# A change to a kernel

A Trainium2 kernel in Tile. Each change is traced through the code before it is run; then its result is given, and at the end why.

## The inputs

From the reference program:

~~~python
D_MODEL = 1024
BATCH = 1
SEQ = 1024
DEPTH = 2
D_INNER = 2 * D_MODEL
D_MLSTM = D_INNER // 2
D_RET = D_INNER - D_MLSTM
N_HEADS_MLSTM = 4
N_HEADS_RET = 4
HD_M = D_MLSTM // N_HEADS_MLSTM
HD_R = D_RET // N_HEADS_RET
CONV_K = 4
CHUNK = 64
EPS = 1e-6
ROPE_BASE = 10000.0
D_IN_PROJ = 5 * D_MLSTM + 2 * N_HEADS_MLSTM + 4 * D_RET
kernel_name = 'hybrid_mlstm_retention_parallel_heads'
_drawn_inputs = setup_inputs
def setup_inputs(seed: int = 0) -> dict:
    key = jax.random.key(seed)
    ks = jax.random.split(key, 16)
    f32 = jnp.float32
    x = jax.random.normal(ks[0], (BATCH, SEQ, D_MODEL), f32)
    c = jax.random.normal(ks[1], (BATCH, D_MODEL), f32)
    offset = jax.random.randint(ks[2], (BATCH, 1), 0, 4096, dtype=jnp.int32)
    positions = offset + jnp.arange(SEQ, dtype=jnp.int32)[None, :]
    w_ada = jax.random.normal(ks[3], (DEPTH, D_MODEL, 3 * D_MODEL), f32) * (0.5 * D_MODEL ** -0.5)
    b_ada = jax.random.normal(ks[4], (DEPTH, 3 * D_MODEL), f32) * 0.02
    norm_g = 1.0 + 0.02 * jax.random.normal(ks[5], (DEPTH, D_MODEL), f32)
    w_in = jax.random.normal(ks[6], (DEPTH, D_MODEL, D_IN_PROJ), f32) * (D_MODEL ** -0.5)
    conv_w = jax.random.normal(ks[7], (DEPTH, CONV_K, 2 * D_MLSTM), f32) * (CONV_K ** -0.5)
    conv_b = jax.random.normal(ks[8], (DEPTH, 2 * D_MLSTM), f32) * 0.02
    b_igate = jax.random.normal(ks[9], (DEPTH, N_HEADS_MLSTM), f32) * 0.1
    b_fgate = (jnp.linspace(3.0, 6.0, N_HEADS_MLSTM, dtype=f32)[None, :]
               + 0.1 * jax.random.normal(ks[10], (DEPTH, N_HEADS_MLSTM), f32))
    gn_m = 1.0 + 0.02 * jax.random.normal(ks[11], (DEPTH, D_MLSTM), f32)
    gn_r = 1.0 + 0.02 * jax.random.normal(ks[12], (DEPTH, D_RET), f32)
    w_out = jax.random.normal(ks[13], (DEPTH, D_INNER, D_MODEL), f32) * (D_INNER ** -0.5)
    final_g = 1.0 + 0.02 * jax.random.normal(ks[14], (D_MODEL,), f32)
    return {'x': x, 'c': c, 'positions': positions, 'w_ada': w_ada, 'b_ada': b_ada,
            'norm_g': norm_g, 'w_in': w_in, 'conv_w': conv_w, 'conv_b': conv_b,
            'b_igate': b_igate, 'b_fgate': b_fgate, 'gn_m': gn_m, 'gn_r': gn_r,
            'w_out': w_out, 'final_g': final_g}
def setup_inputs(seed=0):
    import zlib
    import numpy as np
    out = dict(_drawn_inputs(seed))
    spreads = {}
    factors = {'norm_g': 6.316,
     'conv_b': 64.0,
     'b_igate': 200.0,
     'gn_m': 22.254,
     'gn_r': 8.0,
     'final_g': 24.489}
    for name, (base, spread) in spreads.items():
        noise = np.random.default_rng([zlib.crc32(name.encode()), seed]).standard_normal(out[name].shape)
        drawn = base * np.exp(spread * noise) if base else spread * noise
        out[name] = __import__('jax').numpy.asarray(drawn.astype(out[name].dtype))
    for name, factor in factors.items():
        out[name] = (out[name] * factor).astype(out[name].dtype)
    return out
~~~

## The kernel

This version passes the check below. Parts that the changes do not touch are left out, as marked.

~~~python
import math
from contextlib import ExitStack
import numpy as np
import concourse.bass as bass
import concourse.tile as tile
from concourse import mybir
from concourse.masks import make_identity
from concourse._compat import with_exitstack
F32 = mybir.dt.float32
F32R = mybir.dt.float32r
I32 = mybir.dt.int32
AF = mybir.ActivationFunctionType
ALU = mybir.AluOpType
PSUM = bass.MemoryType.PSUM
DRAM = bass.MemoryType.DRAM
P = 128
D = 1024
T = 1024
DEPTH = 2
HD = 256
NH = 4
KT = D // P
HALF = 512
CH = 256
NCH = T // CH
EPS = 1e-6
OFF_MQ, OFF_MK, OFF_MV, OFF_MO, OFF_MZ, OFF_I = 0, 1024, 2048, 3072, 4096, 5120
OFF_RQ, OFF_RK, OFF_RV, OFF_RZ = 5128, 6152, 7176, 8200
MAG_Q = 1.5 * 2.0 ** 17
MAG_I = 1.5 * 2.0 ** 23
BIG = 1e30
GAMMA = [1.0 - 2.0 ** (-5.0 - h) for h in range(NH)]
C_FREQ = 0
C_GS = 1
C_EPS = 9
N_CONST = 17
def shape_constants():
    c = np.zeros((P, N_CONST), np.float32)
    step = np.arange(128, dtype=np.float32) * (np.float32(1.0) / np.float32(127.0))
    c[:, C_FREQ] = np.float32(1.0) / (10000.0 ** step.astype(np.float64)).astype(np.float32)
    p = np.arange(P, dtype=np.float64)
    for h in range(NH):
        for tt in range(2):
            c[:, C_GS + 2 * h + tt] = GAMMA[h] ** (-(p + 128 * tt))
            c[:, C_EPS + 2 * h + tt] = EPS * 256.0 * GAMMA[h] ** (-2.0 * (p + 128 * tt))
    return c
def two_pi_split():
    c = 1.0 / (2.0 * math.pi)
    def top(v):
        m, e = math.frexp(v)
        return math.ldexp(round(m * 4096.0) / 4096.0, e)
    c1 = top(c)
    c2 = top(c - c1)
    return c1, c2, float(np.float32(c - c1 - c2))
@with_exitstack
def tile_hybrid_trunk(ctx, tc, x, c, positions, w_ada, b_ada, norm_g, w_in, conv_w, conv_b,
                      b_igate, b_fgate, gn_m, gn_r, w_out, final_g, consts, out):
    nc = tc.nc
    V, A, G, PE, Q = nc.vector, nc.scalar, nc.gpsimd, nc.tensor, nc.sync
    x = x[0]
    out = out[0]
    cst = ctx.enter_context(tc.tile_pool(name="cst", bufs=1))
    big = ctx.enter_context(tc.tile_pool(name="big", bufs=59))
    wrk = ctx.enter_context(tc.tile_pool(name="wrk", bufs=2))
    dpool = ctx.enter_context(tc.tile_pool(name="dram", bufs=1, space=DRAM))
    pp = ctx.enter_context(tc.tile_pool(name="pp", bufs=4, space=PSUM))
    pa = ctx.enter_context(tc.tile_pool(name="pa", bufs=4, space=PSUM))
    uid = [0]
    def nm(s):
        uid[0] += 1
        return f"{s}_{uid[0]}"
    def bt(dt=F32, n=512):
        return big.tile([P, n], dt, tag="b", name=nm("b"))
    def wt(tag, n, bufs, dt=F32):
        return wrk.tile([P, n], dt, tag=tag, bufs=bufs, name=nm(tag))
    def ps_a():
        return pa.tile([P, 512], F32, tag="a", name=nm("pa"))
    def ps_p():
        return pp.tile([P, 512], F32, tag="p", name=nm("pp"))
    def f(ap):
        return ap.bitcast(F32)
    clock = [0]
    pending = []
    def launch(gen, delay=0):
        uid[0] += 1
        pending.append([clock[0] + delay, uid[0], gen])
    def tick():
        clock[0] += 1
        while True:
            due = [p for p in pending if p[0] <= clock[0]]
            if not due:
                return
            p = min(due, key=lambda q: (q[0], q[1]))
            try:
                p[0] = clock[0] + next(p[2])
            except StopIteration:
                pending.remove(p)
    def drain():
        while pending:
            tick()
    def run_units(gen):
        for _ in gen:
            tick()
    def mm3(o, lt, rt, start, stop):
        PE.matmul(o, lt[0], rt[0], start=start, stop=False)
        PE.matmul(o, lt[0], rt[1], start=False, stop=False)
        PE.matmul(o, lt[1], rt[0], start=False, stop=stop)
    ident = cst.tile([P, P], F32, tag="ident", name="ident")
    make_identity(nc, ident)
    ones = cst.tile([P, P], F32, tag="ones", name="ones")
    V.memset(ones, 1.0)
    mhalf = cst.tile([P, 4], F32, tag="mhalf", name="mhalf")
    V.memset(mhalf, -0.5)
    rmask = cst.tile([P, 384], F32, tag="rmask", name="rmask")
# ... lines 115 to 117 left out
    kc = cst.tile([P, N_CONST], F32, tag="kc", name="kc")
    Q.dma_start(kc, consts)
    xdr = [dpool.tile([P, D], F32, name=f"xdr{i}") for i in range(8)]
    ndr = [[[dpool.tile([8, 32, HALF], F32, name=f"ndr{l}_{h}_{i}") for i in range(2)] for h in range(8)]
           for l in range(DEPTH)]
    gdr = [[[[dpool.tile([P, HALF], F32, name=f"gdr{l}_{h}_{m}_{i}") for i in range(2)] for m in range(2)]
            for h in range(8)] for l in range(DEPTH)]
    kdr = [[[dpool.tile([HD, HALF], F32, name=f"kdr{l}_{h}_{i}") for i in range(2)] for h in range(8)]
           for l in range(DEPTH)]
    mdr = [dpool.tile([NH, T], F32, name=f"mdr{l}") for l in range(DEPTH)]
    cols = [None, None]
    gsh = [cst.tile([P, 2, KT], F32, tag=f"gsh{l}", name=f"gsh{l}") for l in range(DEPTH)]
    def load_cols_raw(l, q):
        rows = wt("rows", P, 2)
        q.dma_start(rows[0:8, :], norm_g[l].rearrange("(r c) -> r c", c=P))
        q.dma_start(rows[8:24, :], conv_b[l].rearrange("(r c) -> r c", c=P))
        q.dma_start(rows[24:88, :], conv_w[l].rearrange("t (r c) -> (t r) c", c=P))
        q.dma_start(rows[88:96, :], gn_m[l].rearrange("(r c) -> r c", c=P))
        q.dma_start(rows[96:104, :], gn_r[l].rearrange("(r c) -> r c", c=P))
        q.dma_start(rows[104:128, :], b_ada[l].rearrange("(r c) -> r c", c=P))
        bg = cst.tile([P, 1], F32, tag=f"bg{l}", name=f"bg{l}")
        q.dma_start(bg[0:4, :], b_fgate[l].unsqueeze(1))
        q.dma_start(bg[32:36, :], b_igate[l].unsqueeze(1))
        return rows, bg
    def load_cols(l, rb):
        rows, bg = rb
        pt = ps_a()
        PE.transpose(pt[:, 0:P], rows, ident)
        cl = cst.tile([P, P], F32, tag=f"cols{l}", name=f"cols{l}")
        V.tensor_copy(cl, pt[:, 0:P])
        V.tensor_scalar(cl[:, 88:96], cl[:, 88:96], 0.25, None, ALU.mult)
        V.tensor_scalar(cl[:, 96:104], cl[:, 96:104], 0.5, None, ALU.mult)
        cols[l] = (cl, bg)
    def gn_col(l, h, ct):
        return cols[l][0][:, 88 + 2 * h + ct:89 + 2 * h + ct]
    cact = cst.tile([P, KT], F32, tag="cact", name="cact")
    cth = cst.tile([P, KT], F32, tag="cth", name="cth")
    def load_cact(crow):
        pt = ps_a()
        PE.transpose(pt[:, 0:8], crow[0:8, :], ident[0:8, 0:8])
        A.activation(cth, pt[:, 0:8], AF.Tanh, scale=0.5)
        V.scalar_tensor_tensor(cact, cth, 1.0, pt[:, 0:8], ALU.add, ALU.mult)
        V.tensor_scalar(cact, cact, 0.5, None, ALU.mult)
    def finish_gsh(l, k, n, psh, psc):
        cl = cols[l][0]
        V.tensor_tensor(gsh[l][:, 1, k:k + n], psh, cl[:, 104 + k:104 + k + n], ALU.add)
        t1 = wt("sm1", 4, 2)[:, 0:n]
        V.scalar_tensor_tensor(t1, psc, 1.0, cl[:, 112 + k:112 + k + n], ALU.add, ALU.add)
        V.tensor_tensor(gsh[l][:, 0, k:k + n], t1, cl[:, k:k + n], ALU.mult)
    def ada_load(l, g):
        raws = []
        for part in range(4):
            for which in range(2):
                raw = bt().rearrange("p (a b) -> p a b", a=2)
                Q.dma_start(raw, w_ada[l, part * 256:(part + 1) * 256, which * D + g * 256:which * D + (g + 1) * 256]
                            .rearrange("(a p) b -> p a b", p=P))
                raws.append(raw)
        return raws
    def ada_products(raws, g, pad):
        for part in range(4):
            for which in range(2):
                for a in range(2):
                    for i in range(2):
                        o = g * 32 + (which * 2 + i) * 8 + part * 2 + a
                        PE.matmul(pad[:, o:o + 1], raws[part * 2 + which][:, a, i * P:(i + 1) * P],
                                  cact[:, part * 2 + a:part * 2 + a + 1], start=True, stop=True)
    def ada_finish(g, pad):
        t4 = wt("sm4", 4, 2)
        V.tensor_reduce(t4, pad[:, g * 32:(g + 1) * 32].rearrange("p (c k) -> p c k", k=8), mybir.AxisListType.X,
                        ALU.add)
        finish_gsh(0, 2 * g, 2, t4[:, 0:2], t4[:, 2:4])
# ... lines 189 to 203 left out
    def ada_columns_later(l):
        for half in range(2):
            accs = []
            for which in range(2):
                yield from ada_rows(l, which * D + half * 512, accs)
            pt = ps_a()
            for which in range(2):
                for i in range(4):
                    PE.matmul(pt[:, which * 4 + i:which * 4 + i + 1], accs[which][:, i * P:(i + 1) * P], ones[:, 0:1],
                              start=True, stop=True)
            finish_gsh(l, half * 4, 4, pt[:, 0:4], pt[:, 4:8])
            yield 1
    def gate_rows(l, res):
        for half in range(2):
# ... lines 218 to 228 left out
    def norm_scale(xt, sst, act_rows=()):
        for tt in range(4):
            for cc in range(2):
                if tt in act_rows:
                    A.activation(xt[tt][cc], xt[tt][cc], AF.Copy, scale=sst[tt])
                else:
                    V.tensor_scalar(xt[tt][cc], xt[tt][cc], sst[tt], None, ALU.mult)
    def norm_transpose(xt, k):
        pt = ps_a()
        for tt in range(4):
            PE.transpose(pt[:, tt * P:(tt + 1) * P], xt[tt][k // 4][:, (k % 4) * P:(k % 4 + 1) * P], ident)
        return pt
    def norm_split(l, pt, hT, half, k, on_act=False):
        hf = wt("acc", 512, 4)
        if on_act:
            A.activation(hf, pt, AF.Identity, scale=gsh[l][:, 0, k:k + 1], bias=gsh[l][:, 1, k:k + 1])
        else:
            V.tensor_scalar(hf, pt, gsh[l][:, 0, k:k + 1], gsh[l][:, 1, k:k + 1], ALU.mult, ALU.add)
        hH, hL = bt(F32R), bt(F32R)
        A.copy(hH, hf)
        G.tensor_tensor(hL, hf, f(hH), ALU.subtract)
        hT[k][half] = (hH, hL)
    def load_w_raw(src, c0, n):
        kk = 512 // n
        raws = []
        for p in range(KT // kk):
            raw = wt("raw", 512, 3)
            Q.dma_start(raw.rearrange("p (a b) -> p a b", a=kk),
                        src[p * kk * P:(p + 1) * kk * P, c0:c0 + n].rearrange("(a p) b -> p a b", p=P))
            raws.append(raw)
            yield raw
    def split_w(raw, n):
        wH, wL = wt("wH", 512, 5, F32R), wt("wL", 512, 5, F32R)
        split_to((wH, wL), raw)
        return [(wH[:, a * n:(a + 1) * n], wL[:, a * n:(a + 1) * n]) for a in range(512 // n)]
    def load_w(src, c0, n):
        res = []
        for raw in load_w_raw(src, c0, n):
            res += split_w(raw, n)
        return res
    def half_block(pt, w, hT, half, k0, k1):
        for k in range(k0, k1):
            mm3(pt, w[k], hT[k][half], k == 0, k == KT - 1)
    def proj_units(w, hT, evac):
        for half in range(2):
            pt = ps_p()
            for k0 in (0, 4):
                half_block(pt, w, hT, half, k0, k0 + 4)
                if k0:
                    evac(half, pt)
                yield
    rdr = [[dpool.tile([P, HALF], F32, name=f"rdr{i}{j}") for i in range(2)] for j in range(2)]
# ... lines 281 to 349 left out
        for half in range(2):
# ... lines 351 to 355 left out
    def gate_chain(l, pgs, gt):
        bg = cols[l][1]
        COL = wt("COL", 8 * 16, 1)
# ... lines 359 to 361 left out
        for half in range(2):
# ... lines 363 to 371 left out
        for half in range(2):
# ... lines 373 to 376 left out
        for half in range(2):
# ... lines 378 to 388 left out
            V.tensor_tensor(lir[0:4], lir[0:4], liq[0:4], ALU.subtract)
            T4, uh, mx = bt(), bt(), bt()
            G.memset(T4, 0.0)
            V.tensor_tensor(uh[0:4], liq[0:4], bq[0:4], ALU.subtract)
            V.tensor_copy(T4[0:4], uh[0:4])
            V.tensor_tensor(T4[32:36], lir[0:4], br[0:4], ALU.subtract)
            V.tensor_tensor_scan(mx[0:4], on4[0:4], uh[0:4], prev.get("mx", 0.0), ALU.mult, ALU.max)
            Q.dma_start(mdr[l][:, half * HALF:(half + 1) * HALF], mx[0:4])
            V.tensor_copy(T4[64:68], mx[0:4])
            V.tensor_tensor(uh[0:4], bq[0:4], mx[0:4], ALU.add)
            V.tensor_tensor(T4[96:100], uh[0:4], br[0:4], ALU.add)
            prev = {"bq": bq[0:4, 511:512], "br": br[0:4, 511:512], "mx": mx[0:4, 511:512]}
            T4s.append(T4)
        yield 12
        for half in range(2):
            T4 = T4s[half]
            pt = ps_a()
            for i in range(4):
                PE.transpose(pt[:, i * P:(i + 1) * P], T4[:, i * P:(i + 1) * P], ident)
            V.tensor_copy(C4[:, half * 4:(half + 1) * 4],
                          pt.rearrange("p (t k h) -> p t k h", t=4, k=4)[:, :, :, 0:4])
        ME = wt("ME", 16, 1)
# ... lines 411 to 436 left out
    def z_evac(res, m, store=None):
        def evac(half, pz):
            th = wt("th", 512, 5)
            A.activation(th, pz, AF.Tanh, scale=0.5)
            g = wt("g", 512, 4)
            V.scalar_tensor_tensor(g, th, 1.0, pz, ALU.add, ALU.mult)
            res[m][half] = g
            if store is not None:
                Q.dma_start(store[m][half], g)
        return evac
    def o_evac(res, m, store):
        def evac(half, po):
            th = wt("th", 512, 5)
            A.activation(th, po, AF.Tanh, scale=0.5)
            V.scalar_tensor_tensor(res[m][half], th, 1.0, res[m][half], ALU.add, ALU.mult)
            Q.dma_start(store[m][half], res[m][half])
        return evac
    def zcol(hg, m):
        return (OFF_MZ if hg < 4 else OFF_RZ) + (hg % 4) * HD + m * P
    def ocol(hg, m):
        return OFF_MO + hg * HD + m * P
    def gate_path(l, hg, hT, res, m0=0, m1=2):
        for m in range(m0, m1):
            w = load_w(w_in[l], zcol(hg, m), P)
            yield from proj_units(w, hT, z_evac(res, m, None if hg < 4 else gdr[l][hg]))
            if hg < 4:
                w = load_w(w_in[l], ocol(hg, m), P)
                yield from proj_units(w, hT, o_evac(res, m, gdr[l][hg]))
# ... lines 465 to 467 left out
        for half in range(2):
# ... lines 469 to 498 left out
    def v0_splits(gt, vraw, vs):
        for j in range(NCH):
            vs.append(v_split(0, gt, vraw[j], j))
            yield 1
    def split_to(dst, src, eng=G):
        A.copy(dst[0], src)
        eng.tensor_tensor(dst[1], src, f(dst[0]), ALU.subtract)
    def q_split(src, res, half):
        for jj in range(2):
            q2 = bt(F32R)
            split_to((q2[:, 0:CH], q2[:, CH:2 * CH]), src[:, jj * CH:(jj + 1) * CH])
            res[half * 2 + jj] = q2
# ... lines 511 to 514 left out
        A.activation(acc, pt, AF.Identity, bias=cl[:, 8 + ct:9 + ct], scale=cl[:, 72 + ct:73 + ct])
# ... lines 516 to 523 left out
        A.activation(th, acc, AF.Tanh, scale=0.5)
        V.scalar_tensor_tensor(acc, th, 1.0, acc, ALU.add, ALU.mult)
        return acc
    def k_store(src, l, hg, m, half):
        zt = wt("th", 512, 5)
        n = HALF - half * CH
        a = n // P
        V.transpose(zt[:, 0:n].rearrange("p (b a c) -> p a b c", a=a, c=32),
                    src[:, 0:n].rearrange("p (a b c) -> p a b c", a=a, c=32))
        Q.dma_start(kdr[l][hg][half][m * P:(m + 1) * P, 0:n], zt[:, 0:n])
    def k_rows(l, hg, j, kt, gt):
        h, ml = hg % 4, hg < 4
        half = j // 2
# ... lines 537 to 562 left out
            def evac(half, pt):
                acc = conv_silu(l, hg, which, m, half, pt, halo)
                if not which:
                    q_split(acc, res[m], half)
                    return
                t2 = (bt(F32R), bt(F32R))
                split_to(t2, acc)
                res[m][half] = t2
                k_store(acc, l, hg, m, half)
                if m:
                    for j in ((0, 1), (2,))[half]:
                        launch(k_rows(l, hg, j, kt, gt), 1)
# ... lines 575 to 578 left out
        def evac0(half, p0):
            s, u = wt("acc", 512, 4), wt("acc", 512, 4)
            V.tensor_tensor(s, p0, cosT[half], ALU.mult)
            V.tensor_tensor(u, p0, sinT[half], ALU.mult)
            su.append((s, u))
# ... lines 584 to 605 left out
    def load_rotary(rot):
        for which in range(2):
            for i in range(2):
                t = wt("dm", 512, 2) if which == 0 else wt("nd", 516, 1) if i == 0 else wt("kw", 512, 1)
                Q.dma_start(t[:, 0:HALF], rdr[which][i])
                rot[which].append(t[:, 0:HALF])
    def attention(l, hg, gt, qT, kT, kt, vs, gp, rot):
        h, ml = hg % 4, hg < 4
        W = HD + 2 if ml else HD
# ... lines 615 to 709 left out
                q = wt("qd", 2, 2)
                V.scalar_tensor_tensor(q, den, -1.0, den, ALU.mult, ALU.max)
                V.tensor_tensor(q, q, gt["em3"][:, h, 2 * j:2 * j + 2], ALU.max)
                V.reciprocal(q, q)
                V.tensor_tensor(va, mv3[:, :, 1], q, ALU.mult)
                V.tensor_tensor(va, va, q, ALU.mult)
                V.tensor_scalar(va, va, EPS, None, ALU.add)
                G.tensor_tensor(rs, va, mhalf[:, 0:2], ALU.pow)
                V.tensor_tensor(rs, rs, q, ALU.mult)
            else:
                V.tensor_tensor(va, mv3[:, :, 1], kc[:, C_EPS + 2 * h:C_EPS + 2 * h + 2], ALU.add)
                G.tensor_tensor(rs, va, mhalf[:, 0:2], ALU.pow)
            nmu = wt("nmu", 2, 2)
            V.scalar_tensor_tensor(nmu, mv3[:, :, 0], -1.0, rs, ALU.mult, ALU.mult)
            n3 = wt("n", 512, 1).rearrange("p (a b) -> p a b", a=2)
            for tt in range(2):
                A.activation(n3[:, tt, :], src[tt], AF.Identity, scale=rs[:, tt:tt + 1], bias=nmu[:, tt:tt + 1])
            nrm[j] = n3
        def finish(j):
            half = j // 2
            if j % 2 == 0:
                st["z"] = wt("zt", 1024, 1)
            z5 = st["z"].rearrange("p (b t c) -> p t b c", b=8, c=32)[:, 2 * (j % 2):2 * (j % 2) + 2]
            V.transpose(z5, nrm[j].rearrange("p a (b c) -> p a b c", c=32))
            if j % 2 == 0:
                return
            for tb in range(4):
                last = Q.dma_start(ndr[l][hg][half][:, :, tb * P:(tb + 1) * P].rearrange("b j t -> j b t"),
                                   st["z"][tb * 32:(tb + 1) * 32, :].rearrange("p (b t) -> p b t", b=8))
            if hg == 3 and j == NCH - 1:
                with tc.issue_after(last.ins):
                    load_rotary(rot)
        scores(0)
        yield 1
        scores(1)
        yield 1
        for j in range(NCH):
            values(j)
            yield 1
            if j < NCH - 1:
                update(j)
            yield 1
            if j + 2 < NCH:
                scores(j + 2)
            if hg != 3:
                yield 1
            finish(j)
            yield 1
    class OutLoads:
        def __init__(self, l):
            self.l, self.yT, self.ready = l, [None] * 16, []
            self.todo = [(half, cc, k) for half in range(2) for cc in range(2) for k in range(16)]
        def stage(self, n=1):
            for half, cc, k in self.todo[:n]:
                raw = wt("raw", 512, 3)
                Q.dma_start(raw, w_out[self.l, k * P:(k + 1) * P, cc * 512:(cc + 1) * 512])
                wH, wL = wt("wH", 512, 5, F32R), wt("wL", 512, 5, F32R)
                split_to((wH, wL), raw, G)
                if cc == 0:
                    hg, ct = k // 2, k % 2
                    yr, gr = wt("g", 512, 4), wt("g", 512, 4)
                    Q.dma_start(yr, ndr[self.l][hg][half].rearrange("b j t -> (b j) t")[ct * P:(ct + 1) * P])
                    Q.dma_start(gr, gdr[self.l][hg][ct][half])
                    g4 = gr.rearrange("p (a b c) -> p a b c", a=4, c=32)
                    V.tensor_tensor(g4, yr.rearrange("p (b a c) -> p a b c", a=4, c=32), g4, ALU.mult)
                    y2 = (bt(F32R), bt(F32R))
                    gn = gn_col(self.l, hg, ct)
                    A.activation(y2[0], gr, AF.Copy, scale=gn)
                    V.scalar_tensor_tensor(y2[1], gr, gn, f(y2[0]), ALU.mult, ALU.subtract)
                    self.yT[k] = y2
                self.ready.append((self.yT[k], (wH, wL)))
            del self.todo[:n]
        def take(self):
            self.stage()
            return self.ready.pop(0)
    def out_units(l, half, cc, loads, gb, xnew, ss, done=None):
        banks = [ps_a() if cc else ps_p() for _ in range(4)]
        def product(k, piece, tt):
            (yH, yL), w = piece
            ts = slice(tt * P, (tt + 1) * P)
            mm3(banks[tt], (yH[:, ts], yL[:, ts]), w, k == 0, k == 15)
        together = 12 if done else 16
        for k in range(together):
            piece = loads.take()
            for tt in range(4):
                product(k, piece, tt)
            yield
        if not done:
            out_evac(l, half, cc, banks, gb, xnew, ss, range(4))
        else:
            pieces = [loads.take() for _ in range(together, 16)]
            for tt in range(4):
                for k in range(together, 16):
                    product(k, pieces[k - together], tt)
                out_evac(l, half, cc, banks, gb, xnew, ss, (tt,))
                done((tt,))
                yield
    def out_evac(l, half, cc, banks, gb, xnew, ss, rows):
        for tt in rows:
            row = half * 4 + tt
            xr = bt()
            srcx = x[row * P:(row + 1) * P] if l == 0 else xdr[row]
            Q.dma_start(xr, srcx[:, cc * 512:(cc + 1) * 512])
            tmp = wt("th", 512, 5)
            V.tensor_tensor(tmp, banks[tt], gb[cc], ALU.mult)
            V.tensor_tensor(xr, xr, tmp, ALU.add)
            if l < DEPTH - 1:
                Q.dma_start(xdr[row][:, cc * 512:(cc + 1) * 512], xr)
            A.activation(tmp, xr, AF.Square, accum_out=ss[:, tt, cc:cc + 1])
            xnew[tt][cc] = xr
    def new_ss():
        return cst.tile([P, 8], F32, tag="ss", bufs=2, name=nm("ss")).rearrange("p (a b) -> p a b", a=4)
    def row_rstd(ss, tag, rows=(0, 1, 2, 3)):
        n = len(rows)
        s = cst.tile([P, 4], F32, tag=tag, bufs=2, name=nm("s"))[:, 0:n]
        V.tensor_tensor(s, ss[:, rows[0]:rows[-1] + 1, 0], ss[:, rows[0]:rows[-1] + 1, 1], ALU.add)
        rs = cst.tile([P, 4], F32, tag=tag + "r", bufs=2, name=nm("rs"))
        V.tensor_scalar(s, s, 1.0 / D, EPS, ALU.mult, ALU.add)
        G.tensor_tensor(rs[:, 0:n], s, mhalf[:, 0:n], ALU.pow)
        return [rs[:, tt:tt + 1] for tt in range(n)]
    def norm_later(l, xt, ss, hT, half):
        sst = row_rstd(ss, "nrm")
        norm_scale(xt, sst)
        yield 4
        for k in range(KT):
            norm_split(l, norm_transpose(xt, k), hT, half, k)
            yield 1
    def final_rows(xn, ss, half, fg, rows):
        sst = row_rstd(ss, "nrm", rows)
        for tt in rows:
            V.tensor_tensor(xn[tt][1], xn[tt][1], fg[1], ALU.mult)
        for tt, rs in zip(rows, sst):
            row = half * 4 + tt
            for cc in range(2):
                if cc:
                    V.tensor_scalar(xn[tt][cc], xn[tt][cc], rs, None, ALU.mult)
                else:
                    A.activation(xn[tt][cc], xn[tt][cc], AF.Copy, scale=rs)
                Q.dma_start(out[row * P:(row + 1) * P, cc * 512:(cc + 1) * 512], xn[tt][cc])
    manual = ctx.enter_context(tc.manual_schedule(engines={mybir.EngineType.PE}))
    startup = tc.manual_schedule()
    startup.__enter__()
    hT = [[None, None] for _ in range(KT)]
    def load_x(half):
        xt = [[bt() for _ in range(2)] for _ in range(4)]
        for tt in range(4):
            row = half * 4 + tt
            for cc in range(2):
                Q.dma_start(xt[tt][cc], x[row * P:(row + 1) * P, cc * 512:(cc + 1) * 512])
        return xt
    def squares(xt, ss, tts):
        for tt in tts:
            for cc in range(2):
                o = wt("th", 512, 5)
                if tt % 2:
                    V.scalar_tensor_tensor(o, xt[tt][cc], 1.0, xt[tt][cc], ALU.mult, ALU.mult,
                                           accum_out=ss[:, tt, cc:cc + 1])
                else:
                    A.activation(o, xt[tt][cc], AF.Square, accum_out=ss[:, tt, cc:cc + 1])
    def w_raw(col, p):
        raw = bt()
        Q.dma_start(raw.rearrange("p (a b) -> p a b", a=4),
                    w_in[0, p * 512:(p + 1) * 512, col:col + P].rearrange("(a p) b -> p a b", p=P))
        return raw
    xss = [new_ss(), new_ss()]
    crow = wt("rows", P, 2)
    Q.dma_start(crow[0:8, :], c[0].rearrange("(r c) -> r c", c=P))
    xts = [load_x(0)]
    crb = load_cols_raw(0, A)
    araw = [ada_load(0, 0)]
    rz, ro = [w_raw(zcol(0, 0), 0)], [w_raw(ocol(0, 0), 0)]
    araw.append(ada_load(0, 1))
    xts.append(load_x(1))
    araw.append(ada_load(0, 2))
    rz.append(w_raw(zcol(0, 0), 1))
    ro.append(w_raw(ocol(0, 0), 1))
    araw.append(ada_load(0, 3))
    rz1 = [w_raw(zcol(0, 1), p) for p in range(2)]
    load_cact(crow)
    squares(xts[0], xss[0], range(4))
    load_cols(0, crb)
    norm_scale(xts[0], row_rstd(xss[0], "nrm"), (0, 2))
    pad = ps_a()
    ada_products(araw[0], 0, pad)
    ada_finish(0, pad)
    wz, wo = split_w(rz[0], P), split_w(ro[0], P)
    for l in range(DEPTH):
        gt = {}
        gp = [[None, None], [None, None]]
        if l > 0:
            wz, wo = load_w(w_in[l], zcol(0, 0), P), load_w(w_in[l], ocol(0, 0), P)
        pgs = []
        pzo = [[None, None], [None, None]]
        def first(half, k):
            if k == 0:
                pzo[0][half], pzo[1][half] = ps_p(), ps_p()
            half_block(pzo[0][half], wz, hT, half, k, k + 1)
            half_block(pzo[1][half], wo, hT, half, k, k + 1)
        if l == 0:
            seq = [(half, k) for g in range(2) for half in range(2) for k in range(4 * g, 4 * g + 4)]
            for i in range(len(seq) + 2):
                if i < len(seq):
                    half, k = seq[i]
                    pt = norm_transpose(xts[half], k)
                if i >= 2:
                    first(*seq[i - 2])
                if i in (2, 6, 10):
                    g = (i + 2) // 4
                    ada_products(araw[g], g, pad)
                    ada_finish(g, pad)
                if i < len(seq):
                    norm_split(0, pt, hT, half, k)
                if i == 2:
                    squares(xts[1], xss[1], range(4))
                    norm_scale(xts[1], row_rstd(xss[1], "nrm"), (0, 2))
                if i == 6:
                    wz += split_w(rz[1], P)
                    wo += split_w(ro[1], P)
            wz1 = split_w(rz1[0], P)
            startup.__exit__(None, None, None)
            wz1 += split_w(rz1[1], P)
            load_cols(1, load_cols_raw(1, Q))
        else:
            for half in range(2):
                for k in range(KT):
                    first(half, k)
                    tick()
                if half == 0:
                    drain()
        for half in range(2):
            z_evac(gp, 0)(half, pzo[0][half])
            o_evac(gp, 0, gdr[l][0])(half, pzo[1][half])
        if l > 0:
            wz1 = load_w(w_in[l], zcol(0, 1), P)
        run_units(proj_units(wz1, hT, z_evac(gp, 1)))
        vraw = []
        run_units(v0_units(l, load_v0(l), hT, vraw, pgs))
        launch(gate_chain(l, pgs, gt))
        run_units(proj_units(load_w(w_in[l], ocol(0, 1), P), hT, o_evac(gp, 1, gdr[l][0])))
        gb = []
        for hg in range(8):
            ml = hg < 4
            if hg == 0:
                rot = [[], []]
            if hg > 0:
                gp = [[None, None], [None, None]]
                run_units(gate_path(l, hg, hT, gp, 0, 1 if hg == 7 else 2))
            vs = []
            kt = [None] * NCH
            kT = [[None, None], [None, None]]
            qT = [[None] * NCH, [None] * NCH]
            if hg == 4:
                run_units(v_path(l, hg, hT, gt, vs))
            for which, res in ((0, qT), (1, kT)):
                if hg == 0 and which:
                    launch(v0_splits(gt, vraw, vs), 2)
                if ml:
                    run_units(qk_ml(l, hg, which, hT, gt, kt, res))
                else:
                    run_units(qk_ret(l, hg % 4, which, hT, kt, res, *rot))
            if hg not in (0, 4):
                run_units(v_path(l, hg, hT, gt, vs))
            launch(attention(l, hg, gt, qT, kT, kt, vs, gp, rot), 2 if hg == 0 else 0)
            if hg == 7:
                loads = OutLoads(l)
                loads.stage(1)
                run_units(gate_path(l, hg, hT, gp, 1))
                loads.stage(1)
            if hg == 0 and l == 0:
                launch(rotary_tables(), 22)
            if hg == 5:
                launch(gate_rows(l, gb))
            if hg == 2 and l + 1 < DEPTH:
                launch(ada_columns_later(l + 1))
        nhT = [[None, None] for _ in range(KT)]
        if l == DEPTH - 1:
            fg = []
            for cc in range(2):
                t = bt()
                Q.dma_start(t, final_g[cc * 512:(cc + 1) * 512].unsqueeze(0).to_broadcast([P, 512]))
                fg.append(t)
        for half in range(2):
            xn = [[None, None] for _ in range(4)]
            ss = new_ss()
            run_units(out_units(l, half, 0, loads, gb, xn, ss))
            if l < DEPTH - 1:
                run_units(out_units(l, half, 1, loads, gb, xn, ss))
                launch(norm_later(l + 1, xn, ss, nhT, half))
            else:
                for tt in range(4):
                    V.tensor_tensor(xn[tt][0], xn[tt][0], fg[0], ALU.mult)
                if half == 0:
                    run_units(out_units(l, half, 1, loads, gb, xn, ss))
                    final_rows(xn, ss, half, fg, range(4))
                else:
                    run_units(out_units(l, half, 1, loads, gb, xn, ss, lambda rows: final_rows(xn, ss, 1, fg, rows)))
        hT = nhT
_INS = ['x', 'c', 'positions', 'w_ada', 'b_ada', 'norm_g', 'w_in', 'conv_w', 'conv_b', 'b_igate', 'b_fgate',
        'gn_m', 'gn_r', 'w_out', 'final_g']
_OUTS = [((1, T, D), 'float32')]
def kernel(**inputs):
    import numpy as _np
    import concourse.bacc as _bacc
    from concourse.bass_utils import run_bass_kernel_spmd as _run
    nc = _bacc.Bacc("TRN2", target_bir_lowering=False, num_devices=1)
    arrays, args = {}, []
    for name in _INS:
        a = _np.ascontiguousarray(inputs[name])
        arrays[f"in_{name}_dram"] = a
        args.append(nc.dram_tensor(f"in_{name}_dram", a.shape, mybir.dt.from_np(a.dtype), kind="ExternalInput").ap())
    a = shape_constants()
    arrays["in_consts_dram"] = a
    args.append(nc.dram_tensor("in_consts_dram", a.shape, mybir.dt.from_np(a.dtype), kind="ExternalInput").ap())
    for i, (shape, dtype) in enumerate(_OUTS):
        dt = mybir.dt.from_np(_np.dtype(dtype))
        args.append(nc.dram_tensor(f"out_{i}_dram", shape, dt, kind="ExternalOutput").ap())
    with tile.TileContext(nc) as tc:
        tile_hybrid_trunk(tc, *args)
    r = _run(nc, [arrays], core_ids=[0])
    got = tuple(r.results[0][f"out_{i}_dram"] for i in range(len(_OUTS)))
    return got[0]
~~~

## The check

Each version is built for the chip and then run in the instruction-level simulator with its race detector on. The run must end, and the outputs must be finite and agree with the reference within bounds. A version can fail by a data race, a semaphore race, a deadlock, NaN or inf, wrong values, a read of memory that it has not written, or a refusal by the build. The simulator fills memory that was never written with NaN and refuses most reads of bytes that still belong to an earlier tile. Tile gives a tile its slot at its first write; tiles of one tag take their slots in the order in which the code first writes them, while other ready work may be reordered; a deadlock over slots is found when the kernel is built.

## Change 1, to the kernel above

~~~diff
--- before.py
+++ after.py
@@ -907,22 +907,23 @@
             half_block(pzo[1][half], wo, hT, half, k, k + 1)
         if l == 0:
             seq = [(half, k) for g in range(2) for half in range(2) for k in range(4 * g, 4 * g + 4)]
-            for i in range(len(seq) + 2):
-                if i < len(seq):
-                    half, k = seq[i]
-                    pt = norm_transpose(xts[half], k)
-                if i >= 2:
-                    first(*seq[i - 2])
-                if i in (2, 6, 10):
-                    g = (i + 2) // 4
-                    ada_products(araw[g], g, pad)
-                    ada_finish(g, pad)
-                if i < len(seq):
-                    norm_split(0, pt, hT, half, k)
-                if i == 2:
+            script = "T0 S0 T1 S1 T2 F0 A1 S2 T3 S3 F1 N F2 F3 A2 T4 S4 T5 S5 W T6 S6 F4 T7 S7 F5 T8 S8 F6 A3 T9 S9 F7"
+            script += "".join(f" T{i} S{i} F{i - 2}" for i in range(10, 16)) + " F14 F15"
+            for step in script.split():
+                n = int(step[1:] or 0)
+                if step[0] == "T":
+                    pt = norm_transpose(xts[seq[n][0]], seq[n][1])
+                elif step[0] == "S":
+                    norm_split(0, pt, hT, *seq[n])
+                elif step[0] == "F":
+                    first(*seq[n])
+                elif step[0] == "A":
+                    ada_products(araw[n], n, pad)
+                    ada_finish(n, pad)
+                elif step[0] == "N":
                     squares(xts[1], xss[1], range(4))
                     norm_scale(xts[1], row_rstd(xss[1], "nrm"), (0, 2))
-                if i == 6:
+                else:
                     wz += split_w(rz[1], P)
                     wo += split_w(ro[1], P)
             wz1 = split_w(rz1[0], P)
~~~

### Trace

1. The diff has one hunk, inside `if l == 0`.
 - `for i in range(len(seq) + 2)` becomes a loop over a string of steps. T is `norm_transpose` (tag "a" in `pa`), S is `norm_split` (tags "acc" and "b"), F is `first` (tag "p" in `pp`), A is `ada_products` plus `ada_finish` (`pad`, `gsh[0]`, "sm4", "sm1").
 - N is `squares` and `norm_scale` on `xts[1]` ("th", "nrm"). W is the second `split_w` of `rz[1]` and `ro[1]` ("wH", "wL").
 - No shape, operand, engine, buffer count or DMA changes; only the issue order does. The new names are `script`, `step` and `n`.

2. Does the parser cover every step? `int(step[1:] or 0)` gives 0 for "N" and "W", which ignore it. The first literal ends in "F7" and the appended text starts with a space, so no tokens merge.
 - The literal holds T0..T9, S0..S9, F0..F7, A1, A2, A3, N and W. The generator adds T10 S10 F8 through T15 S15 F13, then F14 F15.
 - Each of the 16 T, S and F steps occurs once. The `else` branch is reached by W alone.
 - Does a new name shadow a closure variable? Printed helpers using `n` (such as `bt`, `wt`, `split_w`, `finish_gsh`, `row_rstd`, `k_store`) take it as a parameter or a local. The names `half` and `k` are no longer bound by this loop, but later uses rebind them with `for half in range(2)` and `for k in range(KT)`. Closed.

3. `pt` is one Python variable. Is each S given its own transpose? In the literal, T2 is followed by F0 A1 S2, and every other T is followed at once by its S. No T comes between a T and its S, and no other step rebinds the outer `pt`. Each S reads the right bank.

4. `seq` is (0,0..3), (1,0..3), (0,4..7), (1,4..7). Are the `gsh[0]` columns written before S reads them? `ada_finish(g)` calls `finish_gsh(0, 2 * g, 2, ...)`, so A0 writes k 0,1; A1 writes 2,3; A2 writes 4,5; A3 writes 6,7.
 - S0 and S1 use k=0,1, written by A0 before the loop. S2 uses k=2, and A1 is just ahead of it. S3 uses k=3.
 - S4..S7 are half 1 with k 0..3, all written. S8 uses k=4 and S9 uses k=5, both after A2.
 - S10 uses k=6; A3 sits before T9. S11 uses 7; S12..S15 repeat 4..7.
 - A late A3 would have handed S10 unwritten bytes; its actual place rules that out.

5. Are `xts[1]` rows normalised before their transposes? T4 is the first T with half 1. The order is "F1 N F2 F3 A2 T4", so the in-place `norm_scale(xts[1], ...)` is traced before T4, and the dependency is a plain write then read. `squares(xts[1], xss[1], ...)` precedes `row_rstd(xss[1], "nrm")` inside N. T0..T3 read `xts[0]`, scaled before the loop.

6. Does each F find its operands? F(i) reads `hT[k][half]`, set by S(i).
 - F0 follows S0 and S1. F1 follows S3, F2 and F3 follow S3. F4 follows S6, F5 follows S7, F6 follows S8, F7 follows S9.
 - F8 follows S10, and so on to F13 after S15, then F14 and F15. All are written earlier.
 - Weights: the first `split_w` gives `wz[0..3]`, as `512 // n` is 4. F8 is the first with k=4, and W stands before T6. No index error arises.

7. Accumulation in PSUM: `mm3(pt, w[k], hT[k][half], k == 0, k == KT - 1)`. For half 0 the order is F0..F3 then F8..F11, that is k 0..7; for half 1 F4..F7 then F12..F15. So k=0 starts and k=7 stops each group, in order.
 - Can another `start=True` spoil the open groups? The Trainium skill's PSUM page says a first matmul clears the bits of the whole 2 KiB bank in the quadrants it writes. The `pad` matmuls are in a `pa` tile, the four `pzo` tiles are separate one-bank `pp` tiles, and the transposes use other `pa` tiles.
 - Within `pad` each column is a complete one-matmul group, so cleared bits lose nothing, and earlier columns keep their data. The groups stay intact.

8. Bank collisions: A2 now follows A1 with fewer instructions between. PE writes columns 64..95 of `pad` while VectorE might still reduce columns 32..63. This is one tile, and Tile serialises any same-bank pair of two engines within a tensor, which orders the reduce against the next `ada_products`. The same applies to A3.

9. Slots and deadlock. `tc.manual_schedule()` is open with no engine list, so the printed order on each engine is what matters; here each wait is on something earlier.
 - `pa` has 4: `pad` holds one until A3's reduce, leaving three for transposes; each is freed by its S, which is before the next T.
 - `pp` has 4: F0 takes two, F4 two. None is needed again inside the loop.
 - "wH" and "wL" have 5 each: `wz`, `wo`, two more in W, then `wz1`'s first, which makes five. The sixth comes after F15, the last reader.
 - "acc" has 4 and dies within S and its split. "sm4", "sm1" and "th" die inside their step.

10. Tag "b" has 59 slots. Loaded at startup: 16 for `xts`, 32 for `araw`, 6 for `rz`, `ro` and `rz1`, together 54, so all loads get slots without waiting on compute. A0 frees 8 and the first `split_w` pair frees 2, leaving 44.
 - S0 and S1 give 48, A1 frees 8 to 40, S2 and S3 give 44. T3 is the last reader of four `xts[0]` tiles, so 40. A2 now frees 8 before S4, leaving 32.
 - S4 and S5 give 36, W frees 2 to 34, S6 and S7 give 38, T7 frees 4 to 34. S8 gives 36, A3 frees 8 to 28, then S9..S15 add 14 to at most 42 before further frees. The peak stays far below 59.

11. Do the earlier A2 and A3 wait for something that waits on them? They read `araw[2]` and `araw[3]`, whose `Q.dma_start` lines are all issued before `load_cact`, into slots that need no release. `cact` is written before the loop. The wait may be longer in time, but it has no cycle.

12. New neighbours on VectorE: N now falls between S3 and A2's reduce. Its inputs, like theirs, start at partition 0 on both sides, so no pair starts in different quadrants. The `gsh[0]` columns written by A2 and A3 are disjoint from those read earlier. Semaphores are all Tile's, and none is hand written.

13. The left-out lines of `v0_units` and `gate_chain` run after this loop, and later code sees the same `hT`, `wz1` and `pzo`. The arithmetic per element is unchanged, with the same engines and accumulation order.

14. Weighing: no fault was found on any step. The riskiest moved access is S10's read of `gsh[0]` column 6, closed by A3 standing before T9; next is T4 reading `xts[1]`, closed by N standing before T4. The forecast is that the version passes.

Verdict before the run: it passes the check (chance of passing: 96 in 100).

### Result

The version passed the check. It also gave the right result on a Trainium2 chip.

## Why change 1 passed

A near version read memory that it had not written, or went out of bounds:

~~~text
RuntimeError: Attempt to read data for sbuf tensor gsh0_225 (id: 11) accessed memory that's uninitialized
~~~

From that version to this one:

~~~diff
--- before.py
+++ after.py
@@ -908,11 +908,12 @@
         if l == 0:
             seq = [(half, k) for g in range(2) for half in range(2) for k in range(4 * g, 4 * g + 4)]
-            script = "T0 T1 T2 F0 A1 T3 F1 N F2 F3 A2 T4 T5 W T6 F4 T7 F5 T8 F6 A3 T9 F7"
-            script += "".join(f" T{i} F{i - 2}" for i in range(10, 16)) + " F14 F15"
+            script = "T0 S0 T1 S1 T2 F0 A1 S2 T3 S3 F1 N F2 F3 A2 T4 S4 T5 S5 W T6 S6 F4 T7 S7 F5 T8 S8 F6 A3 T9 S9 F7"
+            script += "".join(f" T{i} S{i} F{i - 2}" for i in range(10, 16)) + " F14 F15"
             for step in script.split():
                 n = int(step[1:] or 0)
                 if step[0] == "T":
-                    half, k = seq[n]
-                    norm_split(0, norm_transpose(xts[half], k), hT, half, k)
+                    pt = norm_transpose(xts[seq[n][0]], seq[n][1])
+                elif step[0] == "S":
+                    norm_split(0, pt, hT, *seq[n])
                 elif step[0] == "F":
                     first(*seq[n])
~~~

The tightest place is k=2. `norm_split` reads `gsh[l][:, 0, k:k + 1]` and `gsh[l][:, 1, k:k + 1]`, and columns 2 and 3 are first written by A1, through `finish_gsh(0, 2 * g, 2, ...)` with g=1. The passing script has "T2 F0 A1 S2": the transpose runs ahead of A1, but the split that needs column 2 comes after it. The other first uses also hold: column 4 at S8 follows A2, and column 6 at S10 follows A3.

The near version had no S step. Its T ran `norm_split(0, norm_transpose(xts[half], k), hT, half, k)`, so "T2 F0 A1" read column 2 of `gsh[0]` before A1 had written it. The message names `gsh0_225` as uninitialized. It does not name the instruction, but T2 is likely, since it is the one T there that precedes the A writing its column: T3 follows A1, T8 and T9 follow A2, T10 follows A3.

The deciding rule is in the message and the check: a read of memory never written is refused, for an operand of `tensor_scalar` as here. Tile orders a read behind a write that comes earlier in the code; here the write came later, so nothing could supply the bytes. The near version on a chip: not run.

The trace in hindsight. The forecast was right. Step 4 decided it: it matched every S with the A that fills its column, and S2 with A1 "just ahead of it" is the near version's fault, closed.

Step 9 is loose on "The sixth comes after F15, the last reader": the sixth does come after F15 in the code, but the "wH" slot that it needs is that of the first, whose last reader is F7, (1,3). Step 10 is false on "The peak stays far below 59": its own startup count is 54, five below; inside the loop the most is 48. Neither changes the outcome.

Step 14 ranked S10 riskiest, though S2 has the least room. Step 9's reading of `tc.manual_schedule()` was a guess, and step 13 rested on left-out lines; the pass does not show how `tc.manual_schedule()` orders work, only that neither point broke the result in the simulator or on the chip.

To carry over. When a change reorders unrolled steps that fill a small table column by column, list for each column the step that first writes it and the step that first reads it. Where a step joins work that needs the column with work that does not, place it by the part that needs it.
